# A change to a kernel

A Trainium2 kernel in raw Bass. Each change is traced through the code before it is run; then its result is given, and at the end why.

## The inputs

From the reference program:

~~~python
D_MODEL = 1024
BATCH = 1
SEQ = 512
DEPTH = 2
LRU_WIDTH = D_MODEL
LRU_BLOCKS = 8
LRU_BLOCK = LRU_WIDTH // LRU_BLOCKS
CONV_WIDTH = 4
LRU_C = 8.0
FOX_HEADS = 16
FOX_HEAD_DIM = D_MODEL // FOX_HEADS
FOX_WIDTH = FOX_HEADS * FOX_HEAD_DIM
FOX_BLOCK = 128
MLSTM_HEADS = 8
MLSTM_HEAD_DIM = D_MODEL // MLSTM_HEADS
MLSTM_WIDTH = MLSTM_HEADS * MLSTM_HEAD_DIM
MLSTM_CHUNK = 64
N_BRANCHES = 3
PEER_HEADS = 8
PEER_TOPK = 16
N_KEYS = 128
N_EXPERTS = N_KEYS * N_KEYS
PEER_QDIM = 256
PEER_HALF = PEER_QDIM // 2
PEER_BLOCK = 64
NORM_EPS = 1e-6
IN_SIZES = (LRU_WIDTH, 3 * FOX_WIDTH, FOX_HEADS, 3 * MLSTM_WIDTH, 2 * MLSTM_HEADS, MLSTM_WIDTH, N_BRANCHES * D_MODEL)
IN_COLS = LRU_WIDTH + 3 * FOX_WIDTH + FOX_HEADS + 3 * MLSTM_WIDTH + 2 * MLSTM_HEADS + MLSTM_WIDTH + N_BRANCHES * D_MODEL
kernel_name = 'hybrid_rglru_fox_mlstm_peer'
~~~

The reference program's inputs, by name, type and shape:

~~~text
x: float32 [1, 512, 1024]
norm1_w: float32 [2, 1024]
w_in: float32 [2, 1024, 11296]
lru_conv_w: float32 [2, 4, 1024]
lru_conv_b: float32 [2, 1024]
lru_wa: float32 [2, 8, 128, 128]
lru_ba: float32 [2, 1024]
lru_wx: float32 [2, 8, 128, 128]
lru_bx: float32 [2, 1024]
lru_lambda: float32 [2, 1024]
fox_fgate_b: float32 [2, 16]
mlstm_igate_b: float32 [2, 8]
mlstm_fgate_b: float32 [2, 8]
mlstm_norm_w: float32 [2, 1024]
merge_gate_b: float32 [2, 3072]
w_br_lru: float32 [2, 1024, 1024]
w_br_fox: float32 [2, 1024, 1024]
w_br_mlstm: float32 [2, 1024, 1024]
w_out: float32 [2, 1024, 1024]
norm2_w: float32 [2, 1024]
peer_wq: float32 [2, 1024, 2048]
peer_subkeys1: float32 [2, 128, 128]
peer_subkeys2: float32 [2, 128, 128]
peer_u: float32 [2, 16384, 1024]
peer_v: float32 [2, 16384, 1024]
final_norm_w: float32 [1024]
~~~

## The kernel

This version passes the check below. Parts that the changes do not touch are left out, as marked.

~~~python
from contextlib import ExitStack
from itertools import chain
import concourse.bass as bass
from concourse import mybir
import numpy as np
F32 = mybir.dt.float32
F32R = mybir.dt.float32r
I32 = mybir.dt.int32
U32 = mybir.dt.uint32
ALU = mybir.AluOpType
ACT = mybir.ActivationFunctionType
AX = mybir.AxisListType
ds = bass.ds
P = 128
SEQ = 512
D = 1024
DEPTH = 2
TT = SEQ // P
KC = D // P
EPS = 1e-6
FOX_H, FOX_D = 16, 64
ML_H, ML_D = 8, 128
CONV = 4
TOPK = 16
N_KEYS = 128
# ... lines 26 to 53 left out
SPILLED = NCHUNK // 4 - KEPT
# ... lines 55 to 57 left out
AHEAD_IN = dict(FQ=12, MB=24, MQ=12, MC=16)
AHEAD_AT = {p: sum(list(AHEAD_IN.values())[:n]) for n, p in enumerate(AHEAD_IN)}
# ... lines 60 to 64 left out
ROUNDS = dict(LRU=2, FZ=1, FV=2, MA=4, FQ=3, MV=2, MB=4, MO=2, MQ=4, MC=4, OUT=2, WQ=4, UE=NCHUNK // 4, VE=NCHUNK // 4)
NROUND = sum(ROUNDS.values())
ROUND0 = {p: sum(list(ROUNDS.values())[:n]) for n, p in enumerate(ROUNDS)}
NSTREAM = 4 * ROUND0["UE"]
# ... lines 69 to 90 left out
def fox_round(i):
    return ("FQ", i - 1) if i else ("FZ", 0)
class Count:
    def __init__(self, sem, plan, credit=0):
        self.sem, self.plan, self.credit, self.start = sem, plan, credit, {}
        n = 0
        for phase, (iters, per) in plan.items():
            self.start[phase] = n
            n += iters * per
        self.total = n
    def at(self, L, phase, i, n):
        return L * self.total + i * self.plan[phase][1] + (self.start[phase] + n + self.credit)
class Chain:
    def __init__(self, eng, count, L, phase, i):
        self.eng, self.count, self.where, self.n = eng, count, (L, phase, i), 0
    def step(self, ins):
        ins.then_inc(self.count.sem, 1)
        self.n += 1
    def wait(self):
        self.eng.wait_ge(self.count.sem, self.count.at(*self.where, self.n))
    def close(self):
# ... lines 112 to 131 stand in the diff
for _i in range(4):
    _next = _i < 3
    FILLS[6] += [f"num{_i}0", f"num{_i}1"] + [f"G{_i + 1}0", f"G{_i + 1}1"] * _next
# ... lines 135 to 137 left out
def build(nc, x_in, w_stream, w_lru, pvec, nrows, fnorm, u_tab, v_tab, out):
# ... lines 139 to 141 left out
    with ExitStack() as ctx:
        def sb(name, shape, dt=F32):
            return ctx.enter_context(nc.sbuf_tensor(name, shape, dt))
        def sem(name):
            return ctx.enter_context(nc.semaphore(name))
        bank = [ctx.enter_context(nc.psum_tensor(f"bank{b}", [P, SEQ], F32)) for b in range(2)]
# ... lines 148 to 156 left out
        att_at = nc.sbuf_base
        att = sb("att", [P, 8192])
# ... lines 159 to 173 left out
        pv = sb("pv", [P, PV_KEPT])
        nwb = sb("nwb", [P, D])
        yT = big[:, 0:KC, :]
        merged = big[:, KC:2 * KC, :]
# ... lines 178 to 189 stand in the diff
        q_scale = sb("q_scale", [P, 2])
        inv = sb("inv", [P, P])
        mask_q = sb("mask_q", [P, P])
        mask_k = sb("mask_k", [P, P])
# ... lines 194 to 199 stand in the diff
        nsp = sb("nsp", [P, KC])
        hnw = sb("hnw", [P, KC])
        lp = sb("lp", [P, 3, KC])
        first_expert = sb("first_expert", [P, 1])
# ... lines 204 to 212 left out
        row_parts = sb("row_parts", [P, 2, SEQ], F32R)
        sel = sb("sel", [P, 4, P], F32R)
        gst_all = nc.alloc_sbuf_tensor_at("gst", [P, 4 * ND], F32, offset=row_parts_at)
        gcol = sb("gcol", [P, TT, ML_H])
# ... lines 217 to 222 left out
        gt = [att[:, 6656 + j * SEQ:6656 + (j + 1) * SEQ] for j in range(2)]
        mtmp = att[:, 7680:7680 + SEQ]
        xc = [merged[:, 0:4, :], yT[:, 4:8, :]]
        R = merged[:, 4:8, :]
# ... lines 227 to 236 stand in the diff
        gb = att[:, 4096:4608]
        gdm = att[:, 4608:5120].rearrange("p (s n) -> p s n", s=4)
        em = att[:, 5120:6144].rearrange("p (a n) -> p a n", a=2)
        hh = att[:, 6144:7168].rearrange("p (a n) -> p a n", a=2)
# ... lines 241 to 298 left out
        pool_step = sem("pool_step")
# ... lines 300 to 305 left out
        proj_done = sem("proj_done")
# ... lines 307 to 318 left out
        out_ready = sem("out_ready")
        waits_taken = sem("waits_taken")
# ... lines 321 to 328 stand in the diff
        filled = {4 + b: Count(sem(f"filled{4 + b}"), {p: n for p, n in work[b].items() if p not in ("ACC", "N1", "N2")}) for b in range(4)}
        one = lambda *names: {n: (1, 1) for n in names}
        layer_done = Count(sem("layer_done"), one("L"), 1)
        each_tile = dict(N1=(1, TT), N2=(1, TT))
        square_done = Count(sem("square_done"), dict(N1=(1, 2 * TT), N2=(1, 2 * TT)))
# ... lines 334 to 337 left out
        xt_filled = Count(sem("xt_filled"), dict(N1=(1, KC), N2=(1, KC)))
# ... lines 339 to 351 left out
        hn_ready = Count(sem("hn_ready"), one("N2"))
        zexp_in = Count(sem("zexp_in"), one("P", "G"))
        zexp_out = Count(sem("zexp_out"), one("P", "G"))
        rows_ready = Count(sem("rows_ready"), dict(G=(1, 3)))
# ... lines 356 to 359 left out
        ea_ready = Count(sem("ea_ready"), dict(LRU=(2, 2)))
        q_ready = Count(sem("q_ready"), dict(LRU=(2, 1)))
# ... lines 362 to 370 stand in the diff
        wts_ready = Count(sem("wts_ready"), dict(MQ=(4, 8)))
        values_centred = Count(sem("values_centred"), dict(MB=(4, 1)), 1)
# ... lines 373 to 379 left out
        best_done = Count(sem("best_done"), dict(WQ=(4, 1)), 1)
        wsm_in = Count(sem("wsm_in"), dict(T=(TT, 1)))
        wsm_out = Count(sem("wsm_out"), dict(T=(TT, 1)))
# ... lines 383 to 391 left out
        dve_step = Count(sem("dve_step"), dict(
            P=(1, 17), GE=(1, 1), LRU=(1, 32), G=(1, 22), FQ=(4, 16), MB=(4, 1), MQ=(4, 6),
            WQ=(3, 82)))
# ... lines 395 to 398 left out
        def stand(eng):
            eng.sem_inc(waits_taken, 1)
# ... lines 401 to 406 left out
        def sums_of(count, L, what, p, i):
            first = int(what in "GM")
# ... lines 409 to 414 left out
        def drnd(L, phase, i):
            return L * NDRAIN + i + DRAIN0[phase]
        def slots_done(L, phase, i, n):
            return 4 * rnd(L, phase, i) + (n + 4)
# ... lines 419 to 424 left out
        def _(sp):
# ... lines 426 to 453 left out
            def ahead_load(L, n, b, to=None):
                src = u_tab[ds(L * N_KEYS * N_KEYS + P * n + 4 * TURN0 * P, P), :].rearrange("(e a) d -> a e d", a=32)
                to = ahead_raw[b] if to is None else to
# ... lines 457 to 464 left out
            def single_rounds(L, ph, r0):
                first, count = AHEAD_AT[ph], AHEAD_IN[ph]
# ... lines 467 to 506 left out
            def query_round(L, i):
                for s in range(4):
                    sp.wait_ge(proj_done, slots_done(L, "WQ", i, s - 3))
                    src = w_stream[L * NSTREAM + (4 * i + (4 * ROUND0["WQ"] + s))].rearrange("(k b) n -> b k n", b=32)
# ... lines 511 to 513 left out
            def load_expert(L, i, s):
                src = u_tab[ds(L * N_KEYS * N_KEYS + 4 * P * i + s * P, P), :].rearrange("(e a) d -> a e d", a=32)
# ... lines 516 to 543 left out
            def load_weights(i, q):
                sp.dma_start(win[q].rearrange("p b i t -> p b (i t)"),
                             w_spill[0:NB - 1, :, ds(4 * WB * i, 4 * WB)].rearrange("b p n -> p b n")).then_inc(w_loaded[q], 16)
            load_params(0)
            with sp.Fori(0, DEPTH) as L:
                sp.wait_ge(layer_done.sem, layer_done.at(L, "L", 0, 0))
                sp.dma_start(wgate, pvec[L][:, PV_KEPT:PV]).then_inc(wgate_ready, 16)
                load_round(L, 0, lambda s: w_stream[L * NSTREAM + s], 2, params_of_half(L))
                with sp.Fori(1, ROUND0["FZ"]) as r:
                    load_round(L, r, lambda s: w_stream[L * NSTREAM + (4 * r + s)])
                load_round(L, ROUND0["FZ"], lambda s: w_stream[L * NSTREAM + (4 * (ROUND0["FQ"] - 1) + s)])
# ... lines 555 to 561 stand in the diff
                with sp.Fori(ROUND0["MQ"], ROUND0["MQ"] + 2) as r:
                    stream_round(L, r)
                single_rounds(L, "MQ", ROUND0["MQ"] + 2)
# ... lines 565 to 603 left out
                sp.wait_ge(chosen.sem, chosen.at(L, "T", DENSE - 1, 1))
# ... lines 605 to 650 left out
        def _(pool):
# ... lines 652 to 669 left out
                nc.gpsimd.memset(starts[:, n:n + 1], float(STARTS[n])).then_inc(starts_ready, 1)
            pool.wait_ge(consts_ready, 5)
            nc.gpsimd.affine_select(out=q_scale[:, 0:1], in_=q_scale[:, 0:1], compare_op=ALU.is_ge, fill=0.0,
# ... lines 673 to 679 stand in the diff
                stand(pool)
                nc.gpsimd.indirect_dma_start(
# ... lines 682 to 684 left out
            def expert_low(L, r, s):
                pool.wait_ge(hi_done.sem, hi_done.at(L, "UE", r, s + 1))
                src = raw[s] if isinstance(r, int) and turned_ahead(r) else ring[2 + s % 2]
# ... lines 688 to 701 left out
            def split_round(L, ph, i, slots=range(4)):
                for s in slots:
                    if ph == "WQ":
                        pool.wait_ge(wq_ready[s], 64 * (ROUNDS["WQ"] * L + i) + 64)
                    else:
                        pool.wait_ge(w_ready[s], loaded(L, ph, i))
                    pool.wait_ge(proj_done, slots_done(L, ph, i, s - 1))
                    split_parts(s % 2, ring[s][:, :], D, L, ph, i, s)
            def split_rounds(L, ph):
                with pool.Fori(0, ROUNDS[ph]) as i:
                    split_round(L, ph, i)
            with pool.Fori(0, DEPTH) as L:
# ... lines 714 to 716 left out
                nc.gpsimd.memset(row_parts[:, :, :].bitcast(F32), 0.0).then_inc(rows_clear, 1)
                pool.wait_ge(wgate_ready, 16 * L + 16)
                pool.wait_ge(proj_done, slots_done(L, "LRU", 0, 0))
                split_parts(1, wgate, KC * GATES, L, "G", 0, 0)
                split_round(L, "LRU", 0, (0,))
                pool.wait_ge(filled[4].sem, filled[4].at(L, "G", 0, 1))
# ... lines 723 to 742 stand in the diff
                def gate_rows(i):
                    for n, at in enumerate((G_AT, M_AT)):
                        nc.gpsimd.tensor_copy(sel[:, 2 * n:2 * n + 2, :], ident[:, at + 2 * i:at + 2 * i + 2]
                                              .unsqueeze(2).to_broadcast([P, 2, P])).then_inc(sel_ready.sem, 1)
                split_round(L, "MQ", 0, (0, 1))
                pool.wait_ge(filled[7].sem, filled[7].at(L, "MQ", 0, 0))
                pool.wait_ge(filled[6].sem, filled[6].at(L, "MQ", 0, 0))
# ... lines 750 to 752 left out
                for i in range(1, 4):
                    pool.wait_ge(filled[6].sem, sums(filled, L, f"G{i - 1}1"))
# ... lines 755 to 771 left out
                        pool.wait_ge(eidx_ready.sem, eidx_ready.at(L, "T", 0, 2))
# ... lines 773 to 782 left out
        def _(pe):
# ... lines 784 to 786 left out
            def fill_wait(b, L, ph, i, n):
                pe.wait_ge(drained[b].sem, drained[b].at(L, ph, i, n))
# ... lines 789 to 899 left out
            with pe.Fori(0, DEPTH) as L:
                turn_tokens(L, "N1")
                pe.wait_ge(split_ready.sem, split_ready.at(L, "G", 0, 1))
# ... lines 903 to 908 left out
                        pe.wait_ge(drained_sem[s], drnd(L, "LRU", i) + 2)
# ... lines 910 to 927 left out
                merge(L, "MA", y_hi_lru, ("LRU", 0, 2))
                pe.wait_ge(rows_ready.sem, rows_ready.at(L, "G", 0, 3))
                fill_wait(7, L, "COLS", 0, 0)
                stand(pe)
# ... lines 932 to 966 stand in the diff
                                                         pr[:, u % 2, kb * P:(kb + 1) * P], ident[:, :])
                            mm.then_inc(filled[6].sem, 1)
                            n6 += 1
                        elif kind == "V":
                            pe.wait_ge(drained_sem[6], drained[6].at(L, "FQ", i, u + 1))
                            fill_wait(7, L, "FQ", i, n7)
# ... lines 973 to 1005 left out
                        pe.wait_ge(drained_sem[s], drnd(L, "MQ", i) + 2)
# ... lines 1007 to 1019 left out
                                pe.wait_ge(wts_ready.sem, wts_ready.at(L, "MQ", i, 4 * p + s + 1))
# ... lines 1021 to 1026 left out
                    pe.wait_ge(ready.sem, ready.at(L, "MQ", i, p + 1))
# ... lines 1028 to 1033 left out
                        pe.wait_ge(sel_ready.sem, sel_ready.at(L, "MQ", 0, 2))
# ... lines 1035 to 1037 left out
                for i in range(4):
                    if i < 3:
                        beside = project_beside(L, "MQ", i + 1, x_parts(xl_mix), 6)
                        share = [4, 2, 2, 2, 2, 2, 2]
                    else:
                        beside = project_beside(L, "MC", 0, x_parts(xl_mix), 6, range(2))
                        share = [4, 1, 1, 1, 1, 0, 0]
                    def dense():
# ... lines 1046 to 1057 left out
                        pe.wait_ge(sel_ready.sem, sel_ready.at(L, "MQ", i + 1, 2))
# ... lines 1059 to 1082 left out
                    pe.wait_ge(y_lo_ready.sem, y_lo_ready.at(L, "MQ", 2, 1))
# ... lines 1084 to 1087 left out
                    pe.wait_ge(y_lo_ready.sem, y_lo_ready.at(L, "MQ", 3, 1))
                    for s in range(2):
                        terms(s, (KC - 2,))
                    pe.wait_ge(y7_lo_ready.sem, y7_lo_ready.at(L, "MQ", 0, 1))
# ... lines 1092 to 1111 left out
                        pe.wait_ge(drained_sem[s], drnd(L, "WQ", i) + 2)
# ... lines 1113 to 1139 left out
                    pe.wait_ge(chosen.sem, chosen.at(L, "T", d, 1))
                    if d == 0:
                        pe.wait_ge(drained_sem[6], drained[6].at(L, "WQ", ROUNDS["WQ"] - 1, 1))
# ... lines 1143 to 1187 left out
                def last_values(i, s):
# ... lines 1189 to 1200 left out
                    mm.then_inc(proj_done, 1)
                last = ROUNDS["VE"] - 1
# ... lines 1203 to 1208 left out
                for s in range(3):
                    expert_values(last, s, False, False)
# ... lines 1211 to 1218 stand in the diff
                nc.scalar.activation(junk[:, 2 * t + h, :], x[:, t, h * SEQ:(h + 1) * SEQ], ACT.Square, scale=D ** -0.5,
                                     accum_out=stat[:, 4 + h, t:t + 1]).then_inc(square_done.sem, 1)
# ... lines 1221 to 1245 left out
                        act.wait_ge(drained_sem[b], drained[b].at(L, "N1", 0, 0))
# ... lines 1247 to 1254 left out
            def proj_wait(L, ph, i, s):
                act.wait_ge(proj_done, slots_done(L, ph, i, s + 1))
# ... lines 1257 to 1261 left out
                act.wait_ge(lru_done.sem, lru_done.at(L, "LRU", i, 1))
# ... lines 1263 to 1269 left out
            def merged_high(L, i):
                act.wait_ge(merged_ready.sem, merged_ready.at(L, "MC", i, 2))
                nc.scalar.copy(m_hi[:, ds(2 * i, 2), :], merged[:, ds(2 * i, 2), :]).then_inc(y_hi_ready.sem, 1)
# ... lines 1273 to 1278 left out
            with act.Fori(0, DEPTH) as L:
                act.wait_ge(layer_done.sem, layer_done.at(L, "L", 0, 0))
                token_factors(L, "N1", values_there(L))
                evac_norm(L, "N1")
                def exponential(ph, tile):
# ... lines 1284 to 1299 stand in the diff
                    nc.scalar.activation(xc[i][:, s, :], bank[s][:, :], ACT.Identity, scale=pcol("conv_w", (CONV - 1) * KC + k),
                                         bias=pcol("conv_b", k)).then_inc(tap_ready.sem, 1)
# ... lines 1302 to 1305 left out
                            act.wait_ge(filled[b].sem, filled[b].at(L, "LRU", i, s // 2 + 1))
# ... lines 1307 to 1310 left out
                    act.wait_ge(la_ready.sem, la_ready.at(L, "LRU", i, 1))
                    if i == 1:
                        act.wait_ge(th_free.sem, th_free.at(L, "LRU", 0, 1))
                    nc.scalar.activation(TH[:, :, :], R, ACT.Tanh).then_inc(ea_ready.sem, 1)
                def decay_exp(i):
                    act.wait_ge(lru_done.sem, lru_done.at(L, "LRU", i, 0))
                    nc.scalar.activation(A, R, ACT.Exp).then_inc(ea_ready.sem, 1)
                def decay_root(i):
                    act.wait_ge(q_ready.sem, q_ready.at(L, "LRU", i, 1))
                    nc.scalar.activation(TH[:, :, :], TH[:, :, :], ACT.Sqrt, scale=-0.25).then_inc(sq_ready.sem, 1)
# ... lines 1321 to 1329 left out
                decay_exp(0)
                last_tap(1, 2)
# ... lines 1332 to 1343 stand in the diff
                values(L, "FV", 0)
                lru_high(L, 1)
                values(L, "FV", 1)
                for j in range(2):
# ... lines 1348 to 1368 stand in the diff
                        if kind == "V":
                            act.wait_ge(filled[7].sem, filled[7].at(L, "FQ", i, n7 + 1))
                            act.wait_ge(rinv_ready.sem, rinv_ready.at(L, "FQ", i, u + 1))
# ... lines 1372 to 1375 left out
                        if kind == "Y":
                            act.wait_ge(filled[7].sem, filled[7].at(L, "FQ", i, n7 + 1))
                            nc.scalar.copy(yT[:, 2 * i + u, :], bank[7][:, :]).then_inc(drained_sem[7], 1)
                            n7 += 1
                            act.wait_ge(drained_sem[7], drained[7].at(L, "FQ", i, n7))
                            if i == 3 and u == 0:
# ... lines 1382 to 1400 stand in the diff
                with act.Fori(0, 2) as i:
                    for s in range(4):
                        proj_wait(L, "MO", i, s)
                        nc.scalar.activation(og[:, 4 * i + s, :], bank[s][:, :], ACT.Tanh, scale=0.5)\
                            .then_inc(drained_sem[s], 1)
                def query_key(i, s):
                    proj_wait(L, "MQ", i, s)
                    nc.scalar.activation(qk[:, s, :], bank[s][:, :], ACT.Copy, scale=ML_D ** -0.5 if s % 2 == 1 else 1.0)\
                        .then_inc(drained_sem[s], 1)
                def decay_row(i, p):
                    act.wait_ge(filled[6].sem, sums(filled, L, f"G{i}{p}"))
                    if p:
                        act.wait_ge(dec_ready.sem, dec_ready.at(L, "MQ", i, TT))
                    nc.scalar.copy(gb, bank[6][:, :]).then_inc(drained_sem[6], 1)
                def decays(i, p):
                    act.wait_ge(drained_sem[6], sums(drained, L, f"G{i}{p}"))
                    act.wait_ge(gdm_ready.sem, gdm_ready.at(L, "MQ", i, p + 1))
                    for k in range(TT):
                        gs = gcol[:, k, 2 * i + p:2 * i + p + 1]
                        if k < TT - 1:
                            nc.scalar.activation(E[:, p, k, P:SEQ - k * P], gb[:, (k + 1) * P:], ACT.Exp,
                                                 scale=-1.0, bias=gs)
# ... lines 1423 to 1431 left out
                    act.wait_ge(ml_y.sem, ml_y.at(L, "MQ", i, p) - 1)
# ... lines 1433 to 1444 left out
                    act.wait_ge(ml_y.sem, ml_y.at(L, "MQ", i, 2))
# ... lines 1446 to 1486 left out
                act.wait_ge(ml_y.sem, ml_y.at(L, "MQ", 3, 1))
                nc.scalar.copy(y_hi[:, 6, :], yT[:, 6, :]).then_inc(y_hi_ready.sem, 1)
                act.wait_ge(ml_y.sem, ml_y.at(L, "MQ", 3, 2))
# ... lines 1490 to 1511 left out
                        act.wait_ge(filled[4 + s].sem, filled[4 + s].at(L, "WQ", i, 1))
                        if s == 0:
                            act.wait_ge(best_done.sem, best_done.at(L, "WQ", i, 0))
# ... lines 1515 to 1517 left out
                    act.wait_ge(wsm_in.sem, wsm_in.at(L, "T", t, 1))
# ... lines 1519 to 1597 left out
                act.wait_ge(g_used.sem, g_used.at(L, "V", 0, 0))
# ... lines 1599 to 1603 left out
        def _(dve):
# ... lines 1605 to 1615 left out
                dve.wait_ge(square_done.sem, square_done.at(L, ph, 0, 2 * k + 2 if ph == "N1" else TT + k + 1))
# ... lines 1617 to 1708 left out
            with dve.Fori(0, DEPTH) as L:
# ... lines 1710 to 1718 left out
                dve.wait_ge(zexp_out.sem, zexp_out.at(L, "P", 0, 1))
# ... lines 1720 to 1727 left out
                dve.wait_ge(filled[4].sem, filled[4].at(L, "G", 0, 1))
# ... lines 1729 to 1734 left out
                def conv(i, s):
                    k = 4 * i + s
                    dve.wait_ge(tap_ready.sem, tap_ready.at(L, "LRU", i, s + 1))
                    for back in range(1, CONV):
                        ins = V.scalar_tensor_tensor(out=xc[i][:, s, back:], in0=bank[s][:, 0:SEQ - back],
# ... lines 1740 to 1746 left out
                def decay(i):
                    for s in range(4):
                        b = 4 + 2 * (s % 2)
                        dve.wait_ge(drained_sem[b], drained[b].at(L, "LRU", i, s // 2 + 1))
                        ins = V.tensor_scalar(R[:, s, :], R[:, s, :], 1.0, nsp[:, 4 * i + s:4 * i + s + 1], ALU.add, ALU.mult)
# ... lines 1752 to 1755 left out
                    dve.wait_ge(drained_sem[5], drained[5].at(L, "LRU", i, 2))
                    dve.wait_ge(drained_sem[7], drained[7].at(L, "LRU", i, 2))
                    for s in range(4):
                        dve.wait_ge(drained_sem[s], drnd(L, "LRU", i) + 2)
                    ins = V.scalar_tensor_tensor(out=TI[i], in0=TI[i], scalar=1.0, in1=xc[i], op0=ALU.add, op1=ALU.mult)
# ... lines 1761 to 1765 left out
                    dve.wait_ge(ea_ready.sem, ea_ready.at(L, "LRU", i, 2))
# ... lines 1767 to 1770 left out
                def recur(i):
                    dve.wait_ge(sq_ready.sem, sq_ready.at(L, "LRU", i, 1))
                    if i == 0:
                        dve.wait_ge(xc_free.sem, xc_free.at(L, "LRU", 0, 1))
                        V.tensor_tensor(TI[i], TI[i], TH[:, :, :], ALU.mult).then_inc(th_free.sem, 1)
                        dve.wait_ge(th_free.sem, th_free.at(L, "LRU", 0, 1))
# ... lines 1777 to 1779 left out
                    for s in range(4):
                        ins = V.tensor_tensor_scan(yT[:, 4 * i + s, :], A[:, s, :], TI[i][:, s, :], 0.0, ALU.mult, ALU.add)
# ... lines 1782 to 1786 left out
                    dve.wait_ge(y_hi_ready.sem, y_hi_ready.at(L, "LRU", i, 1))
# ... lines 1788 to 1806 left out
                def gate_sums():
# ... lines 1808 to 1812 left out
                    dve.wait_ge(zexp_out.sem, zexp_out.at(L, "G", 0, 1))
# ... lines 1814 to 1823 left out
                    dve.wait_ge(drained_sem[4], drained[4].at(L, "G", 0, 1))
# ... lines 1825 to 1839 left out
                    for at, n, row in split_rows:
                        V.tensor_tensor(row_parts[at:at + n, 1, :], row, row_parts[at:at + n, 0, :].bitcast(F32), ALU.subtract)\
                            .then_inc(rows_ready.sem, 1)
# ... lines 1843 to 1846 left out
                for i, pieces in enumerate((10, 10, 5)):
                    if i == 0:
                        next(row_work)
                    merge_round(L, "MA", i)
                    for _ in range(pieces):
# ... lines 1852 to 1886 stand in the diff
                    c.close()
                scores_and_roots(0, first=True)
                with dve.Fori(1, 3) as i:
# ... lines 1890 to 1921 left out
                    dve.wait_ge(drained_sem[6], summed(drained, "G", p, i))
# ... lines 1923 to 1929 left out
                        dve.wait_ge(filled[b].sem, filled[b].at(L, "MQ", i, 2 * p + s // 2 + 1))
                        dve.wait_ge(dec_ready.sem, dec_ready.at(L, "MQ", i, 4 * p + s + 1))
                        V.tensor_tensor(E[:, p, s, 0:n], bank[b][:, 0:n], E[:, p, s, 0:n], ALU.mult)\
                            .then_inc(drained_sem[b], 1)
                        dve.wait_ge(drained_sem[b], drained[b].at(L, "MQ", i, 2 * p + s // 2 + 1))
# ... lines 1935 to 1944 left out
                    dve.wait_ge(dsq_ready.sem, dsq_ready.at(L, "MQ", i, p + 1))
# ... lines 1946 to 1949 left out
                    dve.wait_ge(dev_ready.sem, dev_ready.at(L, "MQ", i, p + 1))
# ... lines 1951 to 1956 left out
                def heads(c, i):
# ... lines 1958 to 1985 left out
                    dve.wait_ge(y_hi_ready.sem, y_hi_ready.at(L, "MQ", 3, 1))
                    V.tensor_tensor(y_lo[:, 6, :], yT[:, 6, :], y_hi[:, 6, :].bitcast(F32), ALU.subtract)\
                        .then_inc(y_lo_ready.sem, 1)
                    dve.wait_ge(y7_hi_ready.sem, y7_hi_ready.at(L, "MQ", 0, 1))
# ... lines 1990 to 2066 left out
                LAST = ROUNDS["WQ"] - 1
# ... lines 2068 to 2080 left out
                        dve.wait_ge(drained_sem[4 + s], drained[4 + s].at(L, "WQ", i, 1))
# ... lines 2082 to 2173 left out
                    dve.wait_ge(wsm_out.sem, wsm_out.at(L, "T", (0, 2, 3, 1)[t], 1))
# ... lines 2175 to 2182 left out
                        dve.wait_ge(gact_ready.sem, gact_ready.at(L, "V", 0, 1))
# ... lines 2184 to 2396 left out
~~~

## The check

Each version is built for the chip and then run in the instruction-level simulator with its race detector on. The run must end, and the outputs must be finite and agree with the reference within bounds. A version can fail by a data race, a semaphore race, a deadlock, NaN or inf, wrong values, a read of memory that it has not written, or a refusal by the build. The simulator fills memory that was never written with NaN and refuses most reads of bytes that still belong to an earlier tile.

## Change 1, to the kernel above

~~~diff
--- before.py
+++ after.py
@@ -112,20 +112,17 @@
         want = self.count.plan[self.where[1]][1]
         assert self.n == want, f"{self.where[1]}: {self.n} steps, {want} planned"
 def fox_steps():
-    seq = [("C", 0)]
+    seq = []
     for k in range(16 + 3):
+        if 2 <= k < 18:
+            seq.append(("T", k - 2))
         if k < 16:
             seq.append(("S", k))
-        if k % 4 == 2 and k < 13:
-            seq.append(("C", k // 4 + 1))
-        if 2 <= k < 18:
-            seq.append(("T", k - 2))
         if k >= 3:
             seq.append(("V", k - 3))
             if (k - 3) % 8 == 7:
                 seq.append(("Y", (k - 3) // 8))
     return seq
-LAST_C = [n for n, (kind, _) in enumerate(e for e in fox_steps() if e[0] in "CVY") if kind == "C"][-1]
 def fox_beside():
     return [kind in "STV" for kind, _ in fox_steps()]
 FILLS = {6: ["G00", "G01"], 7: ["M00", "M01"]}
@@ -178,12 +175,17 @@
         bflat = big[:, :, :].rearrange("p a n -> p (a n)")
         v_sb = vg[:, 0:KC, :].rearrange("p (t a) c -> p t (a c)", t=TT)
         og = vg[:, KC:2 * KC, :]
+        qk_at = nc.sbuf_base
         qk = sb("qk", [P, 4, SEQ])
+        fox_more_at = nc.sbuf_base
         fox_more = sb("fox_more", [P, 2, SEQ])
-        fox_proj = [att[:, 4608:4608 + 4 * SEQ].rearrange("p (a n) -> p a n", a=4), qk]
-        fox_second = [fox_more, att[:, 6656:6656 + 2 * SEQ].rearrange("p (a n) -> p a n", a=2)]
-        fox_q = [[[fox_proj[z][:, 2 * pp, :], fox_second[z][:, pp, :]] for pp in range(2)] for z in range(2)]
-        fox_k = [[fox_proj[z][:, 2 * pp + 1, :] for pp in range(2)] for z in range(2)]
+        fox_raw = [att[:, 4608 + s * SEQ:4608 + s * SEQ + SEQ] for s in range(4)]
+        def fox_tiles(name, at):
+            return nc.alloc_sbuf_tensor_at(name, [P, 2, SEQ], F32R, offset=at)
+        fox_q = [[fox_tiles("fox_q00", qk_at), fox_tiles("fox_q01", qk_at + 8 * SEQ)],
+                 [fox_tiles("fox_q10", att_at + 4 * 3072), fox_tiles("fox_q11", att_at + 4 * 4608)]]
+        fox_k = [[fox_tiles("fox_k00", fox_more_at), fox_tiles("fox_k01", att_at)],
+                 [fox_tiles("fox_k10", att_at + 4 * 6656), fox_tiles("fox_k11", att_at + 4 * 5632)]]
         ident = sb("ident", [P, P])
         scaled_id = dict(N1=[hn[:, t, D - P:D] for t in range(TT)], N2=[att[:, 6656 + t * P:6656 + t * P + P] for t in range(TT)])
         ones = sb("ones", [P, P])
@@ -194,6 +196,7 @@
         iota_i = sb("iota_i", [P, TOPK], I32)
         iota_f = sb("iota_f", [P, TOPK])
         starts = sb("starts", [P, TOPK])
+        of_head = sb("of_head", [P, FOX_H])
         stat = sb("stat", [P, 6, TT])
         nwc = sb("nwc", [P, 2, KC])
         hb = sb("hb", [P, 5 * KC])
@@ -227,10 +230,8 @@
         TI = [og[:, 0:4, :], merged[:, 0:4, :]]
         A = og[:, 4:8, :]
         TH = qk
-        sc = att[:, 0:1024].rearrange("p (a n) -> p a n", a=2)
         pr = att[:, 1024:2048].rearrange("p (a n) -> p a n", a=2)
         pT = att[:, 2048:3072].rearrange("p (a n) -> p a n", a=2)
-        cb = att[:, 3072:4096].rearrange("p (a n) -> p a n", a=2)
         ytok = att[:, 4096:4608].rearrange("p (t n) -> p t n", t=TT)
         nmax, rsum, rinv = (floor[:, 0, 16 * n:16 * n + 16] for n in range(3))
         E = att[:, 0:4096].rearrange("p (a s n) -> p a s n", a=2, s=4)
@@ -321,8 +322,8 @@
         final_step = sem("final_step")
         drained_sem = [sem(f"drained{b}") for b in range(8)]
         drained = [Count(drained_sem[s], {p: (n, 1) for p, n in DRAINS.items()}, 1) for s in range(4)]
-        work = [dict(N1=(1, 1), G=(1, int(b == 0)), LRU=(2, 2), COLS=(1, int(b == 3)),
-                     FQ=(4, (8, 8, 16, 22)[b]), MQ=(4, (4, 4, 4, 6)[b]), N2=(1, 1), WQ=(4, 1),
+        work = [dict(N1=(1, 1), G=(1, int(b == 0)), LRU=(2, 2), COLS=(1, 2 * int(b == 3)),
+                     FQ=(4, (8, 8, 16, 18)[b]), MQ=(4, (4, 4, 4, 6)[b]), N2=(1, 1), WQ=(4, 1),
                      UT=(DENSE, int(b == 2)), UW=(WROUNDS, 2 * int(b < 2)), ACC=(1, 1))
                 for b in range(4)]
         drained += [Count(drained_sem[4 + b], {p: n for p, n in work[b].items() if p != "UT"}, 1) for b in range(4)]
@@ -362,9 +363,12 @@
         sq_ready = Count(sem("sq_ready"), dict(LRU=(2, 1)))
         lru_done = Count(sem("lru_done"), dict(LRU=(2, 1)), 1)
         merged_ready = Count(sem("merged_ready"), dict(MB=(4, 2), MC=(4, 2)), 1)
-        sel_ready = Count(sem("sel_ready"), dict(FQ=(4, 1), MQ=(4, 2)))
+        sel_ready = Count(sem("sel_ready"), dict(MQ=(4, 2)))
+        fox_high = [Count(sem(f"fox_high{pp}"), dict(FQ=(3, 2))) for pp in range(2)]
+        fox_first_high = Count(sem("fox_first_high"), dict(FQ=(1, 5)))
+        fox_first_low = Count(sem("fox_first_low"), dict(FQ=(1, 4)))
+        fox_sums_ready = Count(sem("fox_sums_ready"), dict(FQ=(1, 1)))
         srow_ready = Count(sem("srow_ready"), dict(FQ=(4, 16)))
-        prob_ready = Count(sem("prob_ready"), dict(FQ=(4, 16)), 2)
         rinv_ready = Count(sem("rinv_ready"), dict(FQ=(4, 16)))
         gdm_ready = Count(sem("gdm_ready"), dict(MQ=(4, 2)))
         dec_ready = Count(sem("dec_ready"), dict(MQ=(4, 8)))
@@ -555,7 +559,7 @@
                 with sp.Fori(ROUND0["FV"], ROUND0["FQ"]) as r:
                     load_round(L, r, lambda s: w_stream[L * NSTREAM + (4 * r + (s - 4))])
                 stream_round(L, ROUND0["FQ"])
-                sp.wait_ge(filled[7].sem, filled[7].at(L, "COLS", 0, 1))
+                sp.wait_ge(filled[7].sem, filled[7].at(L, "COLS", 0, 2))
                 single_rounds(L, "FQ", ROUND0["FQ"] + 1)
                 ahead_rounds(L, ROUND0["MB"], AHEAD_AT["MB"], AHEAD_IN["MB"])
                 ahead_store(L, AHEAD_AT["MQ"] - 1, 1)
@@ -673,7 +677,11 @@
                                     base=FOX_D - 1, pattern=[[0, 1]], channel_multiplier=-1).then_inc(pool_step, 1)
             nc.gpsimd.affine_select(out=q_scale[:, 1:2], in_=q_scale[:, 1:2], compare_op=ALU.is_ge, fill=0.0,
                                     base=-FOX_D, pattern=[[0, 1]], channel_multiplier=1).then_inc(pool_step, 1)
-            pool.wait_ge(pool_step, 10)
+            for hp, at in enumerate((FOX_D + ML_H, ML_H)):
+                of_half = lambda a: a.rearrange("p (n z) -> p z n", z=2)[:, hp, :]
+                nc.gpsimd.tensor_tensor(of_half(of_head[:, :]), of_half(ident[:, at:at + FOX_H]),
+                                        of_half(ident[:, at + 32:at + 32 + FOX_H]), ALU.add).then_inc(pool_step, 1)
+            pool.wait_ge(pool_step, 12)
             def gather(L, table, n):
                 if n >= NG:
                     pool.wait_ge(g_used.sem, g_used.at(L, "U", 0, n - NG + 1))
@@ -723,20 +731,10 @@
                 stand(pool)
                 split_round(L, "LRU", 0, (1, 2, 3))
                 split_round(L, "LRU", 1)
-                def forget_rows(i):
-                    nc.gpsimd.tensor_copy(sel[:, :, :], ident[:, ds(4 * i + ML_H, 4)]
-                                          .unsqueeze(2).to_broadcast([P, 4, P])).then_inc(sel_ready.sem, 1)
                 split_round(L, "FZ", 0)
-                pool.wait_ge(xt_filled.sem, xt_filled.at(L, "N1", 0, 1))
-                stand(pool)
-                forget_rows(0)
                 split_rounds(L, "FV")
                 split_rounds(L, "MA")
-                with pool.Fori(0, 3) as i:
-                    split_round(L, "FQ", i)
-                    pool.wait_ge(filled[7].sem, filled[7].at(L, "FQ", i, LAST_C + 1))
-                    stand(pool)
-                    forget_rows(i + 1)
+                split_rounds(L, "FQ")
                 split_rounds(L, "MV")
                 split_rounds(L, "MB")
                 split_rounds(L, "MO")
@@ -932,35 +930,33 @@
                 for t in range(TT):
                     mm = nc.tensor.transpose(bank[7][:, t * ML_H:(t + 1) * ML_H], g_row[:, t * P:(t + 1) * P],
                                              ident[0:ML_H, 0:ML_H])
-                mm.then_inc(filled[7].sem, 1)
+                    if t % 2:
+                        mm.then_inc(filled[7].sem, 1)
                 for i in range(4):
                     if i < 3:
                         beside = project_beside(L, "FQ", i, x_parts(xl_mix), 2)
                     else:
                         beside = tokens_beside(L, "MV", 0, of_tile(xT), xl_of_tile, 2)
-                    pe.wait_ge(sel_ready.sem, sel_ready.at(L, "FQ", i, 1))
                     n6 = n7 = 0
                     for (kind, u), dense in zip(fox_steps(), fox_beside()):
                         t, h = u % 4, u // 4
                         b = 4 + u % 2
-                        if kind == "C":
-                            fill_wait(7, L, "FQ", i, n7)
-                            for part in range(2):
-                                mm = nc.tensor.matmul(bank[7][:, :], sel[:, u, :], row_parts[:, part, :],
-                                                      start=(part == 0), stop=(part == 1))
-                            mm.then_inc(filled[7].sem, 1)
-                            n7 += 1
-                        elif kind == "S":
+                        if kind == "S":
                             pp, hp = h // 2, h % 2
-                            if u in (0, 8):
+                            if i == 0 and t == 0:
+                                pe.wait_ge(fox_first_low.sem, fox_first_low.at(L, "FQ", 0, (1, 2, 4, 4)[h]))
+                                if h == 3:
+                                    pe.wait_ge(fox_sums_ready.sem, fox_sums_ready.at(L, "FQ", 0, 1))
+                            elif u in (0, 8):
                                 for s in (2 * pp, 2 * pp + 1):
                                     pe.wait_ge(drained_sem[s], drnd(L, *fox_round(i)) + 2)
                             fill_wait(b, L, "FQ", i, u // 2)
-                            nc.tensor.matmul(bank[b][:, 0:(t + 1) * P], fox_q[i % 2][pp][hp][:, t * P:(t + 1) * P],
-                                             fox_k[i % 2][pp][:, 0:(t + 1) * P], start=True, stop=True)\
-                                .then_inc(filled[b].sem, 1)
+                            for a in range(2):
+                                mm = nc.tensor.matmul(bank[b][:, 0:(t + 1) * P], fox_q[pp][hp][:, a, t * P:(t + 1) * P],
+                                                      fox_k[pp][hp][:, a, 0:(t + 1) * P], start=(a == 0), stop=(a == 1))
+                            mm.then_inc(filled[b].sem, 1)
                         elif kind == "T":
-                            pe.wait_ge(prob_ready.sem, prob_ready.at(L, "FQ", i, u + 1))
+                            fill_wait(b, L, "FQ", i, u // 2 + 1)
                             fill_wait(6, L, "FQ", i, n6)
                             for kb in range(t + 1):
                                 mm = nc.tensor.transpose(bank[6][:, kb * P:(kb + 1) * P],
@@ -1211,8 +1207,7 @@
                 last_values(last, 3)
         @block.scalar
         def _(act):
-            act.sem_inc(prob_ready.sem, 2)
-            act.wait_ge(pool_step, 10)
+            act.wait_ge(pool_step, 12)
             for stored in g_stored + w_stored + ahead_stored:
                 act.sem_inc(stored, 16)
             def square_half(t, h):
@@ -1284,16 +1279,61 @@
                     act.wait_ge(zexp_in.sem, zexp_in.at(L, ph, 0, 1))
                     nc.scalar.activation(tile, tile, ACT.Exp).then_inc(zexp_out.sem, 1)
                 exponential("P", lp[:, 0, :])
+                def fox_first(s):
+                    proj_wait(L, "FZ", 0, s)
+                    nc.scalar.activation(fox_raw[s], bank[s][:, :], ACT.Copy, scale=1.0 if s % 2 else FOX_D ** -0.5)\
+                        .then_inc(drained_sem[s], 1)
+                def fox_query_high(i, pp, hp, src, scale):
+                    own, other = slice(64 * hp, 64 * hp + 64), slice(64 - 64 * hp, 128 - 64 * hp)
+                    h = 4 * i + 2 * pp + hp
+                    nc.scalar.activation(fox_q[pp][hp][own, :, :], src[own, :].unsqueeze(1).to_broadcast([64, 2, SEQ]),
+                                         ACT.Copy, scale=scale)
+                    return nc.scalar.copy(fox_q[pp][hp][other, 1, :], of_head[other, h:h + 1].to_broadcast([64, SEQ]))
+                def fox_key_high(pp, hp, src):
+                    own, other = slice(64 * hp, 64 * hp + 64), slice(64 - 64 * hp, 128 - 64 * hp)
+                    nc.scalar.copy(fox_k[pp][hp][own, 0, :], src[own, :])
+                    return nc.scalar.copy(fox_k[pp][hp][other, 0, :], src[own, :])
+                def fox_sums(pp, hp):
+                    for part in range(2):
+                        at = 64 - 64 * hp + 32 * part
+                        ins = nc.scalar.activation(fox_k[pp][hp][at:at + 32, 1, :], row_parts[0:32, part, :].bitcast(F32),
+                                                   ACT.Copy, scale=-1.0)
+                    return ins
                 def fox_query_key(i, s):
-                    proj_wait(L, *fox_round(i), s)
-                    if s % 2:
-                        nc.scalar.copy(fox_k[i % 2][s // 2], bank[s][:, :]).then_inc(drained_sem[s], 1)
+                    pp = s // 2
+                    proj_wait(L, "FQ", i - 1, s)
+                    for hp in range(2):
+                        ins = fox_key_high(pp, hp, bank[s]) if s % 2 else fox_query_high(i, pp, hp, bank[s], FOX_D ** -0.5)
+                    ins.then_inc(fox_high[pp].sem, 1)
+                def fox_first_pair(n):
+                    if n == 0:
+                        act.wait_ge(rows_ready.sem, rows_ready.at(L, "G", 0, 3))
+                        stand(act)
+                        fox_query_high(0, 0, 0, fox_raw[0], 1.0)
+                        ins = fox_query_high(0, 0, 1, fox_raw[0], 1.0)
+                    elif n == 1:
+                        fox_sums(0, 0)
+                        ins = fox_key_high(0, 0, fox_raw[1])
+                    elif n == 2:
+                        act.wait_ge(proj_done, slots_done(L, "MA", 3, 4))
+                        stand(act)
+                        fox_sums(0, 1)
+                        ins = fox_key_high(0, 1, fox_raw[1])
+                    elif n == 3:
+                        act.wait_ge(fox_first_low.sem, fox_first_low.at(L, "FQ", 0, 2))
+                        for j in range(2):
+                            act.wait_ge(drained_sem[2 + j], drnd(L, "MA", 3) + 2)
+                        stand(act)
+                        fox_sums(1, 0)
+                        fox_query_high(0, 1, 0, fox_raw[2], 1.0)
+                        ins = fox_query_high(0, 1, 1, fox_raw[2], 1.0)
                     else:
-                        if i == 1:
-                            act.wait_ge(drained_sem[2 + s // 2], drnd(L, "MA", 3) + 2)
-                        nc.scalar.activation(fox_q[i % 2][s // 2][0], bank[s][:, :], ACT.Copy, scale=q_scale[:, 0:1])
-                        nc.scalar.activation(fox_q[i % 2][s // 2][1], bank[s][:, :], ACT.Copy, scale=q_scale[:, 1:2])\
-                            .then_inc(drained_sem[s], 1)
+                        act.wait_ge(fox_first_low.sem, fox_first_low.at(L, "FQ", 0, 3))
+                        stand(act)
+                        fox_key_high(1, 0, fox_raw[3])
+                        ins = fox_key_high(1, 1, fox_raw[3])
+                    ins.then_inc(fox_first_high.sem, 1)
+                    stand(act)
                 def last_tap(i, s):
                     k = 4 * i + s
                     proj_wait(L, "LRU", i, s)
@@ -1332,12 +1372,12 @@
                 last_tap(1, 3)
                 decay_root(0)
                 for s in range(2):
-                    fox_query_key(0, s)
+                    fox_first(s)
                 act.wait_ge(xc_free.sem, xc_free.at(L, "LRU", 0, 1))
                 lru_gates(1, range(4))
                 lru_high(L, 0)
                 for s in range(2, 4):
-                    fox_query_key(0, s)
+                    fox_first(s)
                 decay_tanh(1)
                 decay_exp(1)
                 decay_root(1)
@@ -1348,21 +1388,21 @@
                     gate(L, "MA", 0, 0, j)
                 exponential("G", rows[:, 1, :])
                 merge_gates(L, "MA", 0, 1)
-                act.wait_ge(filled[7].sem, filled[7].at(L, "COLS", 0, 1))
-                nc.scalar.copy(gcol[:, :, :], bank[7][:, 0:TT * ML_H].rearrange("p (t n) -> p t n", t=TT))\
-                    .then_inc(drained_sem[7], 1)
+                for n in range(3):
+                    fox_first_pair(n)
+                act.wait_ge(filled[7].sem, filled[7].at(L, "COLS", 0, 2))
+                for z in range(2):
+                    nc.scalar.copy(gcol[:, 2 * z:2 * z + 2, :],
+                                   bank[7][:, 2 * z * ML_H:(2 * z + 2) * ML_H].rearrange("p (t n) -> p t n", t=2))\
+                        .then_inc(drained_sem[7], 1)
                 for i in range(4):
-                    n7 = beside = 0
+                    n7 = 0
                     todo = []
-                    for (kind, u), dense in zip(fox_steps(), fox_beside()):
+                    for kind, u in fox_steps():
                         t, h = u % 4, u // 4
                         n = (t + 1) * P
                         if kind == "S":
                             todo.append(u)
-                        if kind == "C":
-                            act.wait_ge(filled[7].sem, filled[7].at(L, "FQ", i, n7 + 1))
-                            nc.scalar.copy(cb[:, u % 2, :], bank[7][:, :]).then_inc(drained_sem[7], 1)
-                            n7 += 1
                         if kind == "T":
                             act.wait_ge(filled[6].sem, filled[6].at(L, "FQ", i, u + 1))
                             nc.scalar.copy(pT[:, u % 2, 0:n], bank[6][:, 0:n]).then_inc(drained_sem[6], 1)
@@ -1382,19 +1422,28 @@
                                 act.wait_ge(ahead_done, AHEAD * L + AHEAD_IN["FQ"])
                             nc.scalar.copy(y_hi[:, ds(2 * i + u, 1), :], yT[:, ds(2 * i + u, 1), :])\
                                 .then_inc(y_hi_ready.sem, 1)
-                        if todo and (kind == "V" or (kind == "T" and u == 0) or (kind == "S" and u < 2)):
+                        if todo and (kind == "V" or (kind == "S" and u < 3)):
                             e = todo.pop(0)
                             ne = (e % 4 + 1) * P
                             act.wait_ge(srow_ready.sem, srow_ready.at(L, "FQ", i, e + 1))
-                            nc.scalar.activation(pr[:, e % 2, 0:ne], sc[:, e % 2, 0:ne], ACT.Exp,
+                            nc.scalar.activation(pr[:, e % 2, 0:ne], bank[4 + e % 2][:, 0:ne], ACT.Exp,
                                                  bias=nmax[:, e:e + 1], accum_out=rsum[:, e:e + 1])\
-                                .then_inc(prob_ready.sem, 1)
-                        beside += dense
-                        if i < 3 and dense and beside % 12 == 1 and beside > 1:
-                            fox_query_key(i + 1, beside // 12 - 1)
+                                .then_inc(drained_sem[4 + e % 2], 1)
+                        if i == 0 and kind == "V" and u in (0, 2):
+                            fox_first_pair(3 + u // 2)
+                        if 0 < i < 3 and kind == "V" and u in (0, 2):
+                            fox_query_key(i, 2 + u // 2)
+                        if i == 3 and kind == "S" and u in (1, 2):
+                            fox_query_key(i, 1 + u)
+                        if kind == "V" and u == 6 and i == 0:
+                            act.wait_ge(fox_first_low.sem, fox_first_low.at(L, "FQ", 0, 4))
+                            fox_sums(1, 1).then_inc(fox_sums_ready.sem, 1)
+                        if kind == "V" and u in (5, 7) and i < 3:
+                            if u == 5:
+                                act.wait_ge(filled[5].sem, filled[5].at(L, "FQ", i, 4))
+                            fox_query_key(i + 1, (u - 5) // 2)
                     assert not todo
-                    if i < 3:
-                        fox_query_key(i + 1, 3)
+                    stand(act)
                 values(L, "MV", 0)
                 values(L, "MV", 1)
                 merge_gates(L, "MB", 1)
@@ -1852,35 +1901,53 @@
                         next(row_work, None)
                 for _ in row_work:
                     pass
+                def fox_low(s, hp, src, scale):
+                    pp = s // 2
+                    own, other = slice(64 * hp, 64 * hp + 64), slice(64 - 64 * hp, 128 - 64 * hp)
+                    if s % 2:
+                        to, hi = fox_k[pp][hp][own, 1, :], fox_k[pp][hp][own, 0, :]
+                    else:
+                        to, hi = fox_q[pp][hp][other, 0, :], fox_q[pp][hp][own, 0, :]
+                    return V.scalar_tensor_tensor(out=to, in0=src[own, :], scalar=scale, in1=hi.bitcast(F32),
+                                                  op0=ALU.mult, op1=ALU.subtract)
+                def fox_first_lows(n):
+                    dve.wait_ge(fox_first_high.sem, fox_first_high.at(L, "FQ", 0, n + 1))
+                    s, heads = ((0, (0, 1)), (1, (0,)), (1, (1,)), (2, (0, 1)), (3, (0, 1)))[n]
+                    for hp in heads:
+                        ins = fox_low(s, hp, fox_raw[s], 1.0)
+                    if n:
+                        ins.then_inc(fox_first_low.sem, 1)
+                def fox_low_part(i, s):
+                    dve.wait_ge(fox_high[s // 2].sem, fox_high[s // 2].at(L, "FQ", i - 1, s % 2 + 1))
+                    fox_low(s, 0, bank[s], 1.0 if s % 2 else FOX_D ** -0.5)
+                    fox_low(s, 1, bank[s], 1.0 if s % 2 else FOX_D ** -0.5).then_inc(drained_sem[s], 1)
+                fox_first_lows(0)
+                fox_first_lows(1)
                 merge_round(L, "MA", 3)
+                fox_first_lows(2)
                 def scores_and_roots(i, first=False, last=False):
                     c = Chain(dve, dve_step, L, "FQ", i)
-                    cn = 0
-                    n7 = {}
-                    count = 0
-                    for kind, u in fox_steps():
-                        if kind in "CVY":
-                            count += 1
-                            n7[kind, u] = count
                     for u in range(17):
                         if u < 16:
-                            t, h = u % 4, u // 4
                             b, n = 4 + u % 2, (u % 4 + 1) * P
-                            if t == 0:
-                                dve.wait_ge(drained_sem[7], drained[7].at(L, "FQ", i, n7["C", h]))
                             dve.wait_ge(filled[b].sem, filled[b].at(L, "FQ", i, u // 2 + 1))
-                            dve.wait_ge(prob_ready.sem, prob_ready.at(L, "FQ", i, u) - 1)
-                            V.tensor_tensor(sc[:, u % 2, 0:n], bank[b][:, 0:n], cb[:, h % 2, 0:n], ALU.subtract)\
-                                .then_inc(drained_sem[b], 1)
-                            dve.wait_ge(drained_sem[b], drained[b].at(L, "FQ", i, u // 2 + 1))
-                            diag = sc[:, u % 2, n - P:n]
+                            diag = bank[b][:, n - P:n]
                             c.step(V.tensor_tensor(diag, diag, mask_q[:, :], ALU.add))
                             c.wait()
-                            V.tensor_reduce(nmax[:, u:u + 1], sc[:, u % 2, 0:n], AX.X, ALU.max, negate=True)\
+                            V.tensor_reduce(nmax[:, u:u + 1], bank[b][:, 0:n], AX.X, ALU.max, negate=True)\
                                 .then_inc(srow_ready.sem, 1)
                         if u >= 1:
-                            dve.wait_ge(prob_ready.sem, prob_ready.at(L, "FQ", i, u))
+                            b = 4 + (u - 1) % 2
+                            dve.wait_ge(drained_sem[b], drained[b].at(L, "FQ", i, (u - 1) // 2 + 1))
                             V.reciprocal(rinv[:, u - 1:u], rsum[:, u - 1:u]).then_inc(rinv_ready.sem, 1)
+                        if u in ((2, 3) if last else (4, 6)):
+                            s = 2 + (u - 2 if last else (u - 4) // 2)
+                            if first:
+                                fox_first_lows(s + 1)
+                            else:
+                                fox_low_part(i, s)
+                        if u in (9, 11) and not last:
+                            fox_low_part(i + 1, (u - 9) // 2)
                         if u % 4 == 3 and (u > 3 and not last or u == 3 and not first):
                             turn_single(L, "FQ", i if u > 3 else i - 1, u // 4 - 1 if u > 3 else 3)
                     low_part(L, "FQ", i, y_lo, yT, y_hi, 2)
~~~

### Trace

**1. Hunks.**
- `fox_steps` loses "C" and moves T before S; `LAST_C` is gone.
- `fox_proj/fox_second` are replaced by `fox_raw` (att 4608..6656) and eight F32R tiles laid on qk, fox_more and att.
- `of_head` is new; `sc` and `cb` are removed.
- `work` bank 7: COLS 1 to 2, FQ 22 to 18.
- `prob_ready` is removed, `sel_ready` loses FQ, and `fox_high`, `fox_first_high`, `fox_first_low`, `fox_sums_ready` are added.
- SP waits COLS 2. Pool makes `of_head` (`pool_step` 12) and drops `forget_rows`.
- PE: two incs in COLS, two-matmul scores, T waits on drained.
- ACT: raw copies, high parts, exp straight from PSUM.
- DVE: low parts, mask in PSUM.

**2. Arithmetic of the packed tiles.** In q, a=0 holds own=hi, other=lo; a=1 holds own=hi, other=`of_head`. In k, a=0 holds own=hi, other=hi; a=1 holds own=lo, other=-sums. The product is hi·hi + lo·hi + hi·lo - sum. The old sum row was `ident[:, 4i+ML_H+h]`, row 8+head. `fox_sums(…,0)` puts part 0 at 64..95 and part 1 at 96..127, so head n lies at 72+n and 104+n. `of_head` for hp=0 uses ident columns 72+n and 104+n; for hp=1, 8+n and 40+n. `of_half` picks n of parity hp, and h=4i+2pp+hp has that parity. The raw copies scale even slots by FOX_D**-0.5 and use 1.0 later; the bank path scales by 0.125 in both high and low. The values agree.

**3. Overlaps (att floats).** k01 0..1024, pr 1024..2048, pT 2048..3072, q10 3072..4096, ytok 4096..4608, q11 4608..5632 (raw0, raw1), k11 5632..6656 (raw2, raw3), k10 6656..7680 (gt). Is raw overwritten early? q11 is written in `fox_first_pair(3)` after `fox_first_low` 2, which DVE reaches after its raw0 and raw1 lows. k11 a=0 lies on raw2 and is written in pair 4 after low 3, the raw2 low. k11 a=1 lies on raw3: DVE writes partitions 64..127 in place from the same elements, and `fox_sums(1,1)` takes 0..63 only after low 4. k10 over gt waits `drnd(L,"MA",3)+2` on banks 2 and 3. k01 waits MA's fourth slot of round 3. q00 and q01 sit on TH; pair 0 waits `rows_ready` 3, incremented in DVE row work started after the recurrences in the printed order. No overlap survives.

**4. ACT reading its own raw copies.** Is there a completion wait between `fox_first(s)` and pair 0? Each copy increments `drained_sem[s]`; PE needs that before filling slot s for FV, and ACT's `values(L,"FV",…)` waits on those projections. The read is ordered through PE, as far as the unprinted `values` body takes all four slots.

**5. First trips at i=0.** DVE runs lows 0 and 1 before `merge_round(MA,3)`; ACT's pairs 0 and 1 follow all MA gates and need only rows that DVE has finished. Pair 2 needs MA projections, whose previous round DVE drained. PE S0 waits low 1 (after high 2), S4 low 2, S8 low 4, S12 low 4 and sums. DVE u=4 waits high 4, which ACT gives at V0 after exp3; DVE u=6 waits high 5, given at V2, which needs low 3 from u=4. ACT V6 writes the last sums; S12 comes at k=12, V6 at k=9. No cycle forms.

**6. Softmax pipeline.** Exps go at S0, S1, S2, then V0..V12 pop 3..15: sixteen, and `todo` empties. Exp2 overwrites pr[0], read by T0; ACT has passed `filled[6]` 1. Exp e at V(e-3) follows ACT's T(e-2). PE T(u) waits drained u//2+1, and credit 1 makes that the exp of u. Bank 4 refills for S2 only after exp0. DVE masks in PSUM, waits its own step, reduces, then `srow_ready` releases ACT, so accesses to a bank are serial. The mask is an fp32 write with one PSUM input. `dve_step` still takes 16.

**7. Middle trip, i=1.** `fox_query_key(2,0)` at V5 waits `filled[5]` 4, which is S7, the last read of pp=0. Dense steps by k=8 number 22; the old placement put slot 0 at 12 and slot 1 at 24, reached before V7. Low parts for slots 0 and 1 run at DVE u=9 and 11, past S9. Slots 2 and 3 are taken at V0 and V2 of the next trip, DVE lows at u=4 and 6, and PE S8 waits drained 2 and 3. The last trip uses S1, S2 against DVE u=2, 3. `fox_high` takes two per trip for three trips, matching `(3,2)`.

**8. Counts.** COLS: PE incs at t=1 and t=3, ACT drains twice, plan 2. FQ on bank 7: 16 V + 2 Y = 18. `fox_first_high` has 5; `fox_first_low` has 4, since n=0 does not increment. `drained_sem[4..5]` passes from DVE to ACT in FQ; every refill waits first, so increments by different engines stay ordered.

**9. Legality.** DVE lows read two operands that both start at `own`, the same quadrant, so the Trainium skill's VectorE warning on two SBUF inputs in different quadrants is not met. ACT blocks start at 0, 32, 64, 96. The F32R tiles are written by ACT and DVE with F32R outputs. Space grows by 64 bytes.

**10. Pool's new reads.** `of_head` reads `ident` on Pool, before `pool.wait_ge(pool_step, 12)`. Is `ident` complete there? The nearest printed wait is `consts_ready` 5; only two of the ten old steps come after it. If `ident` is among the other eight, that wait orders the read with its write where a `consts_ready` increment sits on a later Pool compute instruction, which the printed lines do not show. The GPSIMD page of the Trainium skill names the hazard for partitions of another core; here each partition stays on its core. The lines building `ident` are left out, so this remains open. ACT's wait of 12 covers `of_head` itself.

**11. Removed waits.** Pool's `xt_filled` and `LAST_C` waits served only `sel` writes for FQ; `sel` is now first written for MQ, behind the `filled[7]` and `filled[6]` waits at MQ.

**12. Weighing.** No certain fault was found. The open place is Pool's read of `ident`, a possible data race. The riskiest new access that closes is k11 over raw3, closed by `act.wait_ge(fox_first_low.sem, fox_first_low.at(L, "FQ", 0, 4))`. The forecast is a pass, with a race as the main alternative.

Verdict before the run: it passes the check (chance of passing: 71 in 100).

### Result

The version passed the check. It also gave the right result on a Trainium2 chip.

## Why change 1 passed

A near version failed with a data race:

~~~text
PsumBankConflict: PSUM bank conflict (core 0): Activation READ(bank7) and the earlier PE WRITE(bank7) both use PSUM bank 7, partitions 0-31, and nothing orders them: the earlier instruction is PE instruction #940 and engine Activation is only synchronized with PE instructions through #938.
Prior Instruction I-9806 :  PE Matmult out=[dt.float32@bank7_set+24:[[512, 128], [1, 8]]] in=[dt.float32@ident_set:[[128, 8], [1, 8]], dt.float32@vg_set+7552:[[8192, 8], [1, 128]]] start_tensor_calc=True stop_tensor_calc=True is_transpose=True tile_size=(32, 128) tile_position=(0, 0)  update:S[filled7]++1
[cut]
~~~

From that version to this one:

~~~diff
--- before.py
+++ after.py
@@ -1391,6 +1391,6 @@
                 for n in range(3):
                     fox_first_pair(n)
+                act.wait_ge(filled[7].sem, filled[7].at(L, "COLS", 0, 2))
                 for z in range(2):
-                    act.wait_ge(filled[7].sem, filled[7].at(L, "COLS", 0, z + 1))
                     nc.scalar.copy(gcol[:, 2 * z:2 * z + 2, :],
                                    bank[7][:, 2 * z * ML_H:(2 * z + 2) * ML_H].rearrange("p (t n) -> p t n", t=2))\
@@ -1430,9 +1430,10 @@
                                                  bias=nmax[:, e:e + 1], accum_out=rsum[:, e:e + 1])\
                                 .then_inc(drained_sem[4 + e % 2], 1)
-                        if kind == "V" and u in (0, 2):
-                            if i == 0:
-                                fox_first_pair(3 + u // 2)
-                            else:
-                                fox_query_key(i, 2 + u // 2)
+                        if i == 0 and kind == "V" and u in (0, 2):
+                            fox_first_pair(3 + u // 2)
+                        if 0 < i < 3 and kind == "V" and u in (0, 2):
+                            fox_query_key(i, 2 + u // 2)
+                        if i == 3 and kind == "S" and u in (1, 2):
+                            fox_query_key(i, 1 + u)
                         if kind == "V" and u == 6 and i == 0:
                             act.wait_ge(fox_first_low.sem, fox_first_low.at(L, "FQ", 0, 4))
@@ -1940,6 +1941,6 @@
                             dve.wait_ge(drained_sem[b], drained[b].at(L, "FQ", i, (u - 1) // 2 + 1))
                             V.reciprocal(rinv[:, u - 1:u], rsum[:, u - 1:u]).then_inc(rinv_ready.sem, 1)
-                        if u in (4, 6):
-                            s = 2 + (u - 4) // 2
+                        if u in ((2, 3) if last else (4, 6)):
+                            s = 2 + (u - 2 if last else (u - 4) // 2)
                             if first:
                                 fox_first_lows(s + 1)
~~~

The easiest place to break is bank 7 at COLS. PE issues four transposes into it and increments `filled[7]` under `if t % 2:`, so count 1 covers t=0 and t=1 and count 2 covers all four. ACT copies `gcol` in two halves. Here `act.wait_ge(filled[7].sem, filled[7].at(L, "COLS", 0, 2))` stands before the loop, so both reads follow the last transpose.

The near version waited inside the loop for `z + 1`. Its first copy may read columns 0 to 15 once t=1 is done, and nothing orders it after t=2 and t=3, which write columns 16 to 31 of the same bank. The message fits: the PE write is at `bank7_set+24`, which is 3 * `ML_H`, so t=3, PE #940. ACT is synchronized through #938, so t=1. The ACT instruction is likely the `z` = 0 copy; the message does not print it.

The rule is stated by the message and by the Trainium skill's PSUM page: engines must be kept apart per bank and 32-partition quadrant, and disjoint columns still collide. Splitting the increment gives no legal early read. The effect of the near version on a chip was not run.

Elsewhere the exp reads banks 4 and 5 in place, after `srow_ready`, and PE refills only after `drained`.

The trace in hindsight. The forecast was right, but the deciding spot was only counted. Step 8 says "PE incs at t=1 and t=3, ACT drains twice, plan 2" and never asks which count ACT's first copy awaits, so the bank conflict risk was not closed there. Steps 5 and 6 carry the rest: their counts of lows, highs and sixteen exps recount correctly.

Step 7 is false in "put slot 0 at 12 and slot 1 at 24": `beside % 12 == 1 and beside > 1` fires at 13 and 25. The conclusion holds, since 22 dense steps are reached by V5 and 28 by V7.

Step 4 rested on the unprinted `values`, step 10 on the unprinted writes of `ident`. The pass shows no race in either for the checker; the possible race on `ident` is not in this version.

To carry over. When one completion count over a PSUM bank is split into several, check that a reader on another engine waits for the last write into that bank and quadrant that is not itself held back until the reader has drained it, not merely for the columns it reads.
